# A change to a kernel

A Trainium2 kernel in Tile. Each change is traced through the code before it is run; then its result is given, and at the end why.

## The inputs

From the reference program:

~~~python
D_MODEL = 1024
BATCH = 1
SEQ = 1024
DEPTH = 2
HEAD_DIM = 64
SB_HEADS = 4
MLA_HEADS = 6
MLA_Q_RANK = 256
MLA_KV_RANK = 128
MLA_NOPE = 64
MLA_ROPE = 32
MLA_V = 64
MLA_QK = MLA_NOPE + MLA_ROPE
ROPE_THETA = 10000.0
SW_HEADS = 6
SW_KV_HEADS = 2
WINDOW = 128
REL_BUCKETS = 32
REL_MAX_DIST = 128
BLOCK = 128
D_FF = 2816
CONV_W = 3
EPS = 1e-6
NEG = -1e30
D_MIX = SB_HEADS * HEAD_DIM + MLA_HEADS * MLA_V + SW_HEADS * HEAD_DIM
IN_SPLITS = (SB_HEADS * HEAD_DIM, SB_HEADS * HEAD_DIM, SB_HEADS * HEAD_DIM,
             MLA_Q_RANK, MLA_KV_RANK, MLA_ROPE,
             SW_HEADS * HEAD_DIM, SW_KV_HEADS * HEAD_DIM, SW_KV_HEADS * HEAD_DIM)
D_IN = 3 * SB_HEADS * HEAD_DIM + MLA_Q_RANK + MLA_KV_RANK + MLA_ROPE + (SW_HEADS + 2 * SW_KV_HEADS) * HEAD_DIM
kernel_name = 'hybrid_sb_mla_swa_convffn_block'
~~~

The reference program's inputs, by name, type and shape:

~~~text
x: float32 [1, 1024, 1024]
c: float32 [1, 1024]
positions: int32 [1, 1024]
rel_table: float32 [32, 6]
norm1_g: float32 [2, 1024]
norm2_g: float32 [2, 1024]
w_ada: float32 [2, 1024, 6144]
b_ada: float32 [2, 6144]
w_in: float32 [2, 1024, 1824]
mla_cq_g: float32 [2, 256]
w_uq: float32 [2, 256, 576]
mla_ckv_g: float32 [2, 128]
w_ukv: float32 [2, 128, 768]
mla_qn_g: float32 [2, 96]
mla_kn_g: float32 [2, 96]
sw_qn_g: float32 [2, 64]
sw_kn_g: float32 [2, 64]
sw_sinks: float32 [2, 6]
w_out: float32 [2, 1024, 1024]
w_up: float32 [2, 1024, 5632]
conv_w: float32 [2, 3, 5632]
conv_b: float32 [2, 5632]
w_down: float32 [2, 2816, 1024]
~~~

## The kernel

This version passes the check below. Parts that the changes do not touch are left out, as marked.

~~~python
import math
from contextlib import ExitStack
import numpy as np
import concourse.bass as bass
import concourse.tile as tile
from concourse import bass_utils, mybir
from concourse.masks import make_identity
from concourse._compat import with_exitstack
F32 = mybir.dt.float32
F32R = mybir.dt.float32r
BF16 = mybir.dt.bfloat16
I32 = mybir.dt.int32
# ... lines 13 to 17 left out
P = 128
S = 1024
D = 1024
NB = S // P
KB = D // P
DEPTH = 2
NF = 22
# ... lines 25 to 27 left out
G2 = 11
W5 = 4
WHL = 8
WRAW = 3
HP = 60
LA_M = 3
LA_SB = 1
LA_SW = 2
KA = 4
KN = 1
C_N1, C_N2, C_BADA, C_CW, C_CB = 0, 8, 16, 64, 196
C_CQG, C_CKVG, C_QN, C_KN, C_SQ, C_SK = 240, 242, 243, 244, 245, 246
# ... lines 40 to 43 left out
def hybrid_trunk(ctx, tc, x, cT, pos, rel, w_ada, w_sbqk, w_g3, w_g1, w_g2, w_uq, w_ukv,
# ... lines 45 to 47 left out
    const = ctx.enter_context(tc.tile_pool(name="const", bufs=1))
    sml = ctx.enter_context(tc.tile_pool(name="sml", bufs=2))
    big = ctx.enter_context(tc.tile_pool(name="big", bufs=G4))
    wp = ctx.enter_context(tc.tile_pool(name="wp", bufs=WHL))
# ... lines 52 to 54 left out
    def g4(shape, dt=F32, name="g"):
        return big.tile(shape, dt, tag="g4", name=name)
    def g2(shape, dt=F32, name="h"):
        return big.tile(shape, dt, tag="g2", bufs=G2, name=name)
    def w5(shape, dt=F32, name="w"):
        return big.tile(shape, dt, tag="w5", bufs=W5, name=name)
    def psA(name="pa"):
        return ps.tile([P, S], F32, tag="A", bufs=1, name=name)
    def psB(name="pb"):
        return ps.tile([P, 512], F32, tag="B", bufs=3, name=name)
    def psD(name="pd"):
        return ps.tile([P, 512], F32, tag="D", bufs=3, name=name)
    def mm(o, lh, rh, start, stop):
        pe.matmul(o, lh, rh, start=start, stop=stop)
    def mm3(o, lh, rh, first, last):
        mm(o, lh[0], rh[0], first, False)
        mm(o, lh[0], rh[1], False, False)
        mm(o, lh[1], rh[0], False, last)
    def f(ap):
        return ap.bitcast(F32)
    ident = const.tile([P, P], F32, name="ident")
# ... lines 76 to 84 left out
    for n, (step, base, cm) in enumerate(((-1, -1, 1), (-1, 0, 1), (1, 0, -1))):
# ... lines 86 to 116 left out
    ang = g2([P, NB, 16], name="ang")
    kk = g2([P, NB, 16], name="kk")
# ... lines 119 to 125 left out
    for dst, shift in ((sinT, 0.0), (cosT, 0.25)):
# ... lines 127 to 135 left out
        last_silu.append(act.activation(dst[:], dst[:], AF.Sin))
# ... lines 137 to 139 left out
    x0 = dtile([KB, P, S], F32, "x0")
    x1 = [dtile([KB, P, 512], F32, f"x1_{X}") for X in range(2)]
    LX = [(l, X) for l in range(DEPTH) for X in range(2)]
# ... lines 143 to 149 left out
    d_mix = {(l, X, fb): dtile([P, 2, 512], F32R, f"dmix{l}{X}{fb}") for l, X in LX for fb in range(KB)}
    def dma(o, i):
        o, i = (t.bitcast(F32) if t.dtype == F32R else t for t in (o, i))
        nc.sync.dma_start(o, i)
# ... lines 154 to 161 left out
    def after(ins, prev):
        for p in prev:
            tc.add_manual_dep(ins.ins, p.ins.name, mybir.DependencyInfo(
                mybir.DependencyClass.NoSync, mybir.DependencyReason.DATA), reason="act table order")
    def split_raw(raw, shape, name, lo_eng=None, new=None, prev=()):
        new = new or (lambda n: wp.tile(shape, F32R, tag="whl", name=n))
        hi, lo = new(f"{name}_h"), new(f"{name}_l")
        after(act.copy(hi[:], raw[:]), prev)
        (lo_eng or pool).tensor_tensor(lo[:], raw[:], f(hi[:]), op=ALU.subtract)
        return hi, lo
    def split_w(dram_ap, shape, name, lo_eng=None, new=None):
        raw = wp.tile(shape, F32, tag="wraw", bufs=WRAW, name=f"{name}_r")
        dma(raw[:], dram_ap)
        return split_raw(raw, shape, name, lo_eng, new)
    def junk():
        return sml.tile([P, 256], BF16, tag="junk", bufs=1, name="junk")
    def step(cost, fn, *args):
        return (cost, lambda: fn(*args))
    def run(steps):
        for _, fn in steps:
            fn()
    def merge(main, fill):
        tm, tf = sum(c for c, _ in main), sum(c for c, _ in fill)
        out, i, am, af = [], 0, 0.0, 0.0
        for s in main:
            out.append(s)
            am += s[0]
            while i < len(fill) and af * tm <= tf * am:
                af += fill[i][0]
# ... lines 191 to 215 stand in the diff
            dve.scalar_tensor_tensor(acc[:], raw[:], sil[:, k:k + 1], acc[:],
                                     op0=ALU.mult, op1=ALU.add)
        if k == KB - 1:
            for hf in range(2):
                q = psB(f"adat{l}_{g}_{hf}")
                for j in range(4):
                    jj = hf * 4 + j
                    pe.transpose(q[:, j * P:(j + 1) * P], acc[:, jj * P:(jj + 1) * P], ident[:])
                c0 = g * 8 + hf * 4
                m = mods[l][:, c0:c0 + 4]
                dve.tensor_reduce(m, q[:].rearrange("p (a b) -> p a b", b=P), axis=AX.X, op=ALU.add)
                dve.tensor_tensor(m, m, colt[l][:, C_BADA + c0:C_BADA + c0 + 4], op=ALU.add)
                if g in (1, 4):
                    o = (0 if g == 1 else 8) + hf * 4
                    gcol = (C_N1 if g == 1 else C_N2) + hf * 4
                    dve.scalar_tensor_tensor(amod[l][:, o:o + 4], m, 1.0, colt[l][:, gcol:gcol + 4],
                                             op0=ALU.add, op1=ALU.mult)
    def ada_steps(l, gs):
        return [(0.1, lambda g=g, k=k: ada_step(l, g, k)) for g in gs for k in range(KB)]
# ... lines 235 to 237 left out
    def norm_steps(l, which, X):
        st = {}
        def sums():
            acc = g2([P, 512], name=f"nacc{l}{which}{X}")
            act.activation(acc[:], xsl(X, 0), AF.Square)
            for k in range(1, KB):
                sq = g2([P, 512], name=f"nsq{k}")
                act.activation(sq[:], xsl(X, k), AF.Square)
                dve.tensor_tensor(acc[:], acc[:], sq[:], op=ALU.add)
            q = psB(f"nms{l}{which}{X}")
            for b in range(4):
                mm(q[:, b:b + 1], acc[:, b * P:(b + 1) * P], ones[:, 0:1], True, True)
            v = sml.tile([P, 4], F32, tag="nv", name="nv")
            dve.tensor_scalar(v[:], q[:, 0:4], 1.0 / D, EPS, op0=ALU.mult, op1=ALU.add)
            rsqrt(v[:], 4)
            t = g2([P, 4, P], name="nt")
            dve.tensor_tensor(t[:], ident[:].unsqueeze(1).to_broadcast([P, 4, P]),
                              v[:].unsqueeze(2).to_broadcast([P, 4, P]), op=ALU.mult)
            r = st["r"] = psB(f"nr{l}{which}{X}")
            mm(r[:], ones[:], t[:].rearrange("p a b -> p (a b)"), True, True)
            hs[l, which, X] = ([], [])
        def pair(kp):
            hi = g4([P, 2, 512], F32R, name=f"hh{X}_{kp}")
            lo = g4([P, 2, 512], F32R, name=f"hl{X}_{kp}")
            for j in range(2):
                k = kp * 2 + j
                o = (0 if which == 1 else 8) + k
                a = amod[l][:, o:o + 1]
                o = (0 if which == 1 else 24) + k
                b = mods[l][:, o:o + 1]
                xr = g2([P, 512], name="nxr")
                dve.tensor_tensor(xr[:], xsl(X, k), st["r"][:], op=ALU.mult)
                act.activation(hi[:, j, :], xr[:], AF.Identity, scale=a, bias=b)
                if j:
                    act.activation(xr[:], xr[:], AF.Identity, scale=a, bias=b)
                else:
                    dve.tensor_scalar(xr[:], xr[:], a, b, op0=ALU.mult, op1=ALU.add)
                (dve if j else pool).tensor_tensor(lo[:, j, :], xr[:], f(hi[:, j, :]), op=ALU.subtract)
            hs[l, which, X][0].append(hi)
            hs[l, which, X][1].append(lo)
        return [(1.0, sums)] + [step(0.0, pair, kp) for kp in range(4)]
    def hslice(h, k, c0=0, n=512):
        return (h[0][k // 2][:, k % 2, c0:c0 + n], h[1][k // 2][:, k % 2, c0:c0 + n])
    def combine(o, n, targets, name):
# ... lines 282 to 284 left out
        act.copy(tmp[row0:row0 + 64, :n], o[oth:oth + 64, :n])
        for (_, ap, c, cn) in targets:
            dve.tensor_tensor(ap, o[row0:row0 + 64, c:c + cn], tmp[row0:row0 + 64, c:c + cn], op=ALU.add)
    def mix_out(l, X, fb, src):
        t = g4([P, 2, 512], F32R, name=f"mixo{fb}")
# ... lines 290 to 293 left out
    def proj(l, X):
        col, row = colt[l], rowt[l]
        st = {}
# ... lines 297 to 332 left out
        def sb_block(m):
            wh, wl = split_w(w_sbqk[l, m], [P, KB, P], f"wsb{m}", lo_eng=dve if m % 2 else pool)
# ... lines 335 to 421 left out
        def lat_w(g):
# ... lines 423 to 429 left out
        def up_proj(g, b):
            if b == 0:
                st["ssm", g] = sml.tile([P, 4, 6], F32, tag="ssm", name="ssm")
                st["q", g] = w5([P, 4, 3, 96], name=f"q{g}")
                st["k", g] = w5([P, 4, 3, 98], name=f"k{g}")
                pool.memset(st["k", g][:, :, :, 96:98], 1.0)
            if b % 2 == 0:
                st["v", g] = g4([P, 2, 3, P], F32R, name=f"v{g}_{b}")
            ssm = st["ssm", g]
            bs = slice(b * P, (b + 1) * P)
            la = [st["lat", fb] for fb in range(3)]
            q = psB(f"mq{b}_{g}")
            for k in range(2):
                mm3(q[:, :288], (la[k][:, 0, bs], la[k][:, 1, bs]), st["wq", g][k], k == 0, k == 1)
            q3 = q[:, :288].rearrange("p (h d) -> p h d", d=96)
            qd = st["q", g][:, b]
            act.copy(qd, q3)
# ... lines 447 to 449 left out
            kv = psB(f"mkv{b}_{g}")
            mm3(kv[:, :384], (la[2][:, 0, bs], la[2][:, 1, bs]), st["wkv", g], True, True)
            kv3 = kv[:, :384].rearrange("p (h d) -> p h d", d=P)
            kd = st["k", g][:, b, :, 0:64]
            act.copy(kd, kv3[:, :, 0:64])
# ... lines 455 to 458 left out
            act.copy(vd[:, :, 0:64], kv3[:, :, 64:128])
            dve.tensor_tensor(vd[:, :, 64:128], kv3[:, :, 64:128], f(vd[:, :, 0:64]), op=ALU.subtract)
            if b % 2:
                dma(d_mv[l, X, g][:, b - 1:b + 1], st["v", g][:])
        def qk_apply(g):
# ... lines 464 to 469 left out
            ts = slice(X * 4, X * 4 + 4)
# ... lines 471 to 485 left out
        def ml_operand(hd, qk):
            g, r = hd // 3, hd % 3
            src, gcol, nr, dst = ((st["q", g], C_QN, 96, d_mq), (st["k", g], C_KN, 97, d_mk))[qk]
            t = g4([97, 2, 512], F32R, name=f"mop{hd}")
            q = psB(f"mt{hd}_{qk}")
            for b in range(4):
                pe.transpose(q[0:nr, b * P:(b + 1) * P], src[:, b, r, 0:nr], ident[:])
            act.activation(t[0:nr, 0, :], q[0:nr, :], AF.Copy, scale=col[0:nr, gcol:gcol + 1])
            dve.scalar_tensor_tensor(t[0:96, 1, :], q[0:96, :], col[0:96, gcol:gcol + 1], f(t[0:96, 0, :]),
                                     op0=ALU.mult, op1=ALU.subtract)
            d = dst[l, X, hd]
            dma(d[0, 0:nr, :], t[0:nr, 0, :])
            dma(d[1, 0:96, :], t[0:96, 1, :])
        c1, c2, c3, cs = 4.2, 5.1, 3.9, 5.1
        G1 = [step(c1, tm_block, "wg1", w_g1, 416, b, ev1) for b in range(4)]
        G2 = [step(c2, tm_block, "wg2", w_g2, 512, b, ev2) for b in range(4)]
        SB = [step(cs, sb_block, m) for m in range(4)]
        G3 = [step(c3, tm_block, "wg3", w_g3, 384, b, ev3) for b in range(4)]
        lat = [step(0, lat_rstd), step(0, rope_key), step(0, lat_w, 0)]
        lat += [step(0, lat_scale, b) for b in range(4)]
        lat += [step(0.7, lat_transpose, fb) for fb in range(3)]
# ... lines 507 to 513 stand in the diff
        keyt = g4 if X else g2
        mix = {}
        sw = {}
        def sw_load(g):
            q = sw["q", g] = []
            for r in range(3):
                t = g2([P, 512], F32R, name=f"swq{r}{g}")
                dma(t[:], d_sw[l, X, r][g])
                q.append(t)
            k2 = sw["k", g] = g4([P, 640], F32R, name=f"swk{g}")
            kl = sw["kl", g] = g4([64, 640], F32R, name=f"swkl{g}")
            v = sw["v", g] = g4([P, 5, P], F32R, name=f"swv{g}")
            src = [(1, X, slice(P, 640), slice(0, 512))]
            if X:
                src.append((0, 0, slice(0, P), slice(384, 512)))
            for n, Y, ds, ss in src:
                for p in range(2):
                    dma(k2[p * 64:p * 64 + 64, ds], d_sw[l, Y, 3][g, 0:64, ss])
                dma(kl[0:64, ds], d_sw[l, Y, 3][g, 64:128, ss])
                dma(v[:, 1:5] if n else v[:, 0:1], (d_vsw[l, Y][:] if n else d_vsw[l, Y][:, 3:4])[:, :, g, :])
            t = sw["b", g] = g4([P, 3, 256], name=f"bias{g}")
            for r in range(3):
                base = tz[g * 3 + r]
                dma(t[:, r, :], bass.AP(base.tensor, base.offset + 127, [[383, P], [1, 256]]))
            if g == 0:
                for r in range(3):
                    mix[5 + r] = g2([P, 512], name=f"mix{5 + r}")
                ns = sw["ns"] = sml.tile([P, 6], F32, tag="nsink", name="nsink")
                dve.tensor_scalar(ns[:], row[:, R_SINK:R_SINK + 6], -1.0, None, op0=ALU.mult)
        def sw_front(n, g):
            head = X == 0 and n == 0
            k0 = P if head else n * P
            W, bo = (P, P) if head else (256, 0)
            st = psA(f"sw{n}_{g}")
            s = sw["s", n, g] = g4([P, 3, 256], name=f"sws{n}_{g}")
            s3 = st[:, :768].rearrange("p (r k) -> p r k", k=256)
            ks = slice(k0, k0 + 256)
            for r in range(3):
                q_ = sw["q", g][r][:, n * P:(n + 1) * P]
                mm(s3[:, r, :], q_, sw["k", g][:, ks], r != 1, False)
                mm(s3[:, r, :], q_[0:64], sw["kl", g][0:64, ks], False, r != 0)
# ... lines 555 to 558 left out
            with tc.high_priority(HP):
                dve.tensor_tensor(s[:, :, :W], s3[:, :, :W], sw["b", g][:, :, bo:bo + W], op=ALU.add)
                dve.tensor_reduce(m[:], s[:, :, :W], axis=AX.X, op=ALU.max, negate=True)
                dve.tensor_tensor(m[:], m[:], sw["ns"][:, 3 * g:3 * g + 3], op=ALU.min)
                for r in range(3):
                    act.activation(s[:, r, :W], s[:, r, :W], AF.Exp, bias=m[:, r:r + 1],
                                   accum_out=sm[:, r:r + 1])
            dve.tensor_tensor(e[:], sk, m[:], op=ALU.add)
            act.activation(e[:], e[:], AF.Exp)
# ... lines 568 to 596 stand in the diff
            q2 = g2([P, 512], F32R, name=f"sbq{hd}")
            k2 = keyt([P, LK], F32R, name=f"sbk{hd}")
            kl = keyt([64, LK], F32R, name=f"sbkl{hd}")
            v = keyt([P, 4 * (X + 1), P], F32R, name=f"sbv{hd}")
            dma(q2[:], d_sb[l, X, m][r])
            for Y in range(X + 1):
                ys = slice(Y * 512, Y * 512 + 512)
                src = d_sb[l, Y, 2 + m]
                for p in range(2):
                    dma(k2[p * 64:p * 64 + 64, ys], src[r, 0:64])
                dma(kl[:, ys], src[r, 64:128])
                dma(v[:, Y * 4:Y * 4 + 4], d_vsb[l, Y][:, :, hd, :])
            sbo[hd] = (q2, k2, kl, v)
        def sb_front(hd, u):
            q2, k2, kl, _ = sbo[hd]
            pr = []
            for i in (2 * u, 2 * u + 1):
                L = (i + 1) * P
                qs = slice((i - 4 * X) * P, (i - 4 * X) * P + P)
                st = psA(f"sb{hd}_{i}")
                for c in range(0, L, 512):
# ... lines 618 to 620 left out
                    mm(st[:, c:c + nn], q2[:, qs], k2[:, c:c + nn], True, False)
                    mm(st[:, c:c + nn], q2[0:64, qs], kl[:, c:c + nn], False, not diag)
                    if diag:
                        mm(st[:, L - P:L], identb[:], mask_strict[:], False, True)
                w = keyt([P, LK], name=f"sbw{hd}_{i}")
                a = keyt([P, LK], name=f"sba{hd}_{i}")
                with tc.high_priority(HP):
                    act.activation(a[:, :L], st[:, :L], AF.Sigmoid, scale=-1.0)
                    act.activation(w[:, :L], st[:, :L], AF.Sigmoid)
                dve.tensor_tensor_scan(a[:, 0:L][:, ::-1], a[:, 0:L][:, ::-1],
                                       one1[:].to_broadcast([P, L]), 1.0, op0=ALU.mult, op1=ALU.mult)
# ... lines 632 to 668 stand in the diff
            c = (u - 2 * X) * 256
            combine(o, 256, [(r0, mix[fb][r0:r0 + 64, c:c + 256], 0, 256)], name)
# ... lines 671 to 685 stand in the diff
            q = g4([97, 2, 512], F32R, name=f"mlq{hd}")
            kh = keyt([97, LK], F32R, name=f"mlkh{hd}")
            kl = keyt([96, LK], F32R, name=f"mlkl{hd}")
            v = w5([P, 9, P], F32R, name=f"mlv{hd}")
            pool.memset(f(v[:, 8, :]), 1.0)
            dma(q[0:96], d_mq[l, X, hd][:, 0:96, :].rearrange("a p n -> p a n"))
            for Y in range(X + 1):
                ys = slice(Y * 512, Y * 512 + 512)
                dma(kh[:, ys], d_mk[l, Y, hd][0])
                dma(kl[:, ys], d_mk[l, Y, hd][1, 0:96])
                dma(v[:, Y * 4:Y * 4 + 4], d_mv[l, Y, g][:, :, r, :])
            mlo[hd] = (q, kh, kl, v)
        def row_max(hd, i):
# ... lines 699 to 702 left out
            for c in range(0, L, 512):
                sp = psB(f"mm{hd}_{i}")
# ... lines 705 to 707 left out
                mm(sp[:, 0:nn], q[0:96, 0, i * P:(i + 1) * P], kh[0:96, c:c + nn], True, not diag)
                if diag:
                    mm(sp[:, n - P:n], identb[:], mask_causal[:], False, True)
                with tc.high_priority(HP):
                    dve.tensor_reduce(mxs[hd][:, c // 512, i:i + 1], sp[:, :n], axis=AX.X, op=ALU.max)
        def max_row(hd):
            mx = mxs[hd]
            if X:
                dve.tensor_tensor(mx[:, 0], mx[:, 0], mx[:, 1], op=ALU.max)
            q = psB(f"mr{hd}")
            for i in range(4):
# ... lines 719 to 725 stand in the diff
            i0 = max(j - 4 * X, 0)
            c0 = min(i0 * P, 256)
            sp = psB(f"ms{hd}_{j}")
            ks = slice(j * P, (j + 1) * P)
            diag = j >= 4 * X
            mm(sp[:, c0:], kh[:, ks], q[:, 0, c0:], True, False)
            mm(sp[:, c0:], kh[0:96, ks], q[0:96, 1, c0:], False, False)
            mm(sp[:, c0:], kl[:, ks], q[0:96, 0, c0:], False, not diag)
            if diag:
                mm(sp[:, i0 * P:i0 * P + P], identb[:], mask_causalT[:], False, True)
            v0 = i0 * P
            pf = sml.tile([P, 512], F32, tag="pf", bufs=2, name="pf")
            pt = mpt[hd, j] = g4([P, 2, 512], F32R, name="mpt")
            with tc.high_priority(HP):
                act.activation(pf[:, v0:], sp[:, v0:], AF.Exp)
            if j % 2:
                act.copy(pt[:, 0, v0:], pf[:, v0:])
                dve.tensor_tensor(pt[:, 1, v0:], pf[:, v0:], f(pt[:, 0, v0:]), op=ALU.subtract)
            else:
                dve.tensor_copy(pt[:, 0, v0:], pf[:, v0:])
                pool.tensor_tensor(pt[:, 1, v0:], pf[:, v0:], f(pt[:, 0, v0:]), op=ALU.subtract)
        def pv_back(hd, j):
# ... lines 748 to 750 left out
            pt = mpt.pop((hd, j))
            v = mlo[hd][3]
            vv = bass.AP(v.tensor, v.offset + j * P, [list(v.ap[0]), [(8 - j) * P, 2], [1, P]])
            for i in range(max(j - 4 * X, 0), 4):
                for part in range(2):
                    mm(o[:, i * 256:(i + 1) * 256], pt[:, part, i * P:(i + 1) * P], vv,
                       j == 0 and part == 0 and i % 2 == 0,
                       j == 4 * X + i and part == 1 and i % 2 == 1)
        def pv_out(hd):
            if hd % 2 == 0:
                mixtm[hd // 2] = g2([P, 4, P], name=f"mixtm{hd}")
            mt = mixtm[hd // 2]
            o4 = mo.pop(hd)[:].rearrange("p (a b) -> p a b", b=256)
            rs = sml.tile([P, 4], F32, tag="rs4", bufs=2, name="rs4")
            dve.reciprocal(rs[:], o4[:, :, 128])
            tmp = sml.tile([P, 4, 64], F32, tag="otmp", name="otm")
            act.copy(tmp[:], o4[:, :, 64:128])
            dve.tensor_tensor(tmp[:], o4[:, :, 0:64], tmp[:], op=ALU.add)
            dve.tensor_tensor(mt[:, :, (hd % 2) * 64:(hd % 2) * 64 + 64], tmp[:],
                              rs[:].unsqueeze(2).to_broadcast([P, 4, 64]), op=ALU.mult)
            if hd % 2:
                fb = 2 + hd // 2
                q = psB(f"mxt{fb}")
                for j in range(4):
                    pe.transpose(q[:, j * P:(j + 1) * P], mt[:, j, :], ident[:])
# ... lines 776 to 803 stand in the diff
        def load():
            xt[X] = []
            for kp in range(4):
                t = g4([P, 2, 512], name=f"x_{l}_{X}_{kp}")
                src = x0[2 * kp:2 * kp + 2, :, X * 512:X * 512 + 512] if l == 0 else x1[X][2 * kp:2 * kp + 2]
                dma(t[:], src.rearrange("k p n -> p k n"))
                xt[X].append(t)
        def weights(m):
            if m < KB:
# ... lines 813 to 819 stand in the diff
            weights(m + 1)
            wh, wl = st["w"].pop(m)
            q = psD(f"wo{m}")
            for n, k in enumerate(order):
                t = st["mix"][k]
                mm3(q[:], (wh[:, k, :], wl[:, k, :]), (t[:, 0, :], t[:, 1, :]), n == 0, n == KB - 1)
            dve.scalar_tensor_tensor(xsl(X, m), q[:], gate1[:, m:m + 1], xsl(X, m), op0=ALU.mult, op1=ALU.add)
        return [step(0, load), step(0, weights, 0)], [step(0, load_mix)] + [step(5.1, block, m) for m in range(KB)]
    def ffn(l):
        col = colt[l]
        gate2 = mods[l][:, 40:48]
        ups_all, done, wts = [], [], {}
        def up_w(n):
            if n < len(ups_all):
                (fi, X), gv = ups_all[n]
                key = fi, gv, n if n and ups_all[n - 1] != ((fi, 1 - X), gv) else n - 1
                if key not in wts:
                    wts[key] = split_w(w_up[l, gv * NF + fi], [P, KB, P], f"wu{fi}_{gv}")
                return wts[key]
        def up(n, cv):
            wh, wl = up_w(n)
            up_w(n + 1)
            e, gv = ups_all[n]
            fi, X = e
            mb = gv * NF + fi
            h = hs[l, 2, X]
            q = psD(f"up{fi}_{gv}")
            for k in range(KB):
                mm3(q[:], (wh[:, k, :], wl[:, k, :]), hslice(h, k), k == 0, k == KB - 1)
            c = cv[e, gv] = g2([P, 512], name=f"cv{fi}_{gv}")
            cw = [col[:, C_CW + j * 44 + mb:C_CW + j * 44 + mb + 1] for j in range(3)]
            act.activation(c[:], q[:], AF.Identity, scale=cw[2], bias=col[:, C_CB + mb:C_CB + mb + 1])
            dve.scalar_tensor_tensor(c[:, 1:], q[:, :511], cw[1], c[:, 1:], op0=ALU.mult, op1=ALU.add)
            dve.scalar_tensor_tensor(c[:, 2:], q[:, :510], cw[0], c[:, 2:], op0=ALU.mult, op1=ALU.add)
            if X == 0:
                dve.tensor_copy(ubound[:, mb, :], q[:, 510:512])
# ... lines 856 to 871 stand in the diff
                if fi not in wd:
                    wd[fi] = split_w(w_down[l, fi * P:(fi + 1) * P, :], [P, D], f"wd{fi}")
        def down(g, ents, wd, X, m):
            use = [e for e in g if e[1] == X]
            ms = slice(m * P, (m + 1) * P)
            q = psD(f"dn{X}_{m}")
# ... lines 878 to 901 stand in the diff
    def emit_out(X, b):
        t = g4([P, D], name=f"outt{b}")
        for kh in range(2):
            q = psD(f"outp{b}_{kh}")
            for k in range(4):
                pe.transpose(q[:, k * P:(k + 1) * P], xsl(X, kh * 4 + k)[:, b * P:(b + 1) * P], ident[:])
            (dve.tensor_copy if kh else act.copy)(t[:, kh * 512:kh * 512 + 512], q[:])
        bb = X * 4 + b
        dma(out[bb * P:(bb + 1) * P, :], t[:])
    def spill(X):
        for kp in range(4):
            dma(x1[X][2 * kp:2 * kp + 2].rearrange("k p n -> p k n"), xt[X][kp][:])
    ubound = const.tile([P, 44, 2], F32, name="ubound")
    def bias_tables():
        relt = g2([33, 6], name="relt")
        dve.memset(relt[32:33, :], 1.0)
        dma(relt[0:32, :], rel)
        oht = g2([33, 384], name="oht")
        dma(oht[:], onehot)
        rep = g4([33, 6, P], name="rep")
        dve.tensor_copy(rep[:], relt[:].unsqueeze(2).to_broadcast([33, 6, P]))
        for h in range(6):
            q = psB(f"tzp{h}")
            mm(q[:, :384], rep[:, h, :], oht[:], True, True)
            t = g2([P, 384], name="tz")
            act.copy(t[:], q[:, :384])
            dma(tz[h], t[:])
    def first_weights():
        raws = []
        for kp in range(4):
            raw = wp.tile([P, 2, 416], F32, tag="wraw", bufs=WRAW, name=f"wg1{kp}_r") if kp < WRAW else g4([P, 2, 416], name="wg1_r")
            dma(raw[:], w_g1[0, kp * 256:(kp + 1) * 256, :].rearrange("(k p) n -> p k n", p=P))
# ... lines 934 to 941 stand in the diff
        if b < 4:
            t = w5([P, KB, P], name="xT0")
            t = [t[:, 0:4], t[:, 4:8]]
        else:
            t = [g2([P, 4, P], name="xT0")[:] for _ in range(2)]
        act.activation(sqj[:], xin[b][:], AF.Square, accum_out=xss[:, b:b + 1])
        for kh in range(2):
            q = psD(f"xtp{b}_{kh}")
            for k in range(4):
                kk_ = kh * 4 + k
                pe.transpose(q[:, k * P:(k + 1) * P], xin[b][:, kk_ * P:(kk_ + 1) * P], ident[:])
            spl = act.copy(t[kh], q[:].rearrange("p (k n) -> p k n", n=P))
            dma(x0[kh * 4:kh * 4 + 4, :, b * P:(b + 1) * P].rearrange("k p n -> p k n"), t[kh])
# ... lines 955 to 959 left out
    for e in first[:8]:
        ada_step(0, *e[:2], raw=e[2])
    w1_first = [split_raw(raw, [P, 2, 416], f"wg1{kp}", pool, prev=[spl]) for kp, raw in enumerate(w1_raw)]
    for e in first[8:]:
        ada_step(0, *e[:2], raw=e[2])
    def first_half(X):
        hs[0, 1, X] = his, los = [], []
        def pair(kp):
            hi = g4([P, 2, 512], F32R, name=f"hh{X}_{kp}")
            lo = g4([P, 2, 512], F32R, name=f"hl{X}_{kp}")
            for j in range(2):
                k = kp * 2 + j
                q = psB(f"xn{k}_{X}")
                for b in range(4):
                    pe.transpose(q[:, b * P:(b + 1) * P], xin[X * 4 + b][:, k * P:(k + 1) * P], ident[:])
                a, b_ = amod[0][:, k:k + 1], mods[0][:, k:k + 1]
                xr = g2([P, 512], name="nxr")
# ... lines 977 to 981 left out
                (dve if j else pool).tensor_tensor(lo[:, j, :], xr[:], f(hi[:, j, :]), op=ALU.subtract)
            his.append(hi)
            los.append(lo)
        return [step(1.5, pair, kp) for kp in range(4)]
    NP_ = KA + KN
    for l in range(DEPTH):
        if l == 0:
            run(first_half(0))
            n1B = first_half(1)
            ada = ada_steps(0, range(2, 6))
        else:
            n1B = norm_steps(l, 1, 1)
            ada = []
        pA, pB = proj(l, 0), proj(l, 1)
        mA, mB = mixers(l, 0), mixers(l, 1)
# ... lines 997 to 1017 stand in the diff
        if l + 1 < DEPTH:
            spill(0)
            run(merge(fB[19:] + tail, norm_steps(l + 1, 1, 0)))
            spill(1)
        else:
            run(merge(fB[19:] + tail, [step(1.2, emit_out, 0, b) for b in range(4)]))
# ... lines 1024 to 1028 left out
def _layout(inp):
# ... lines 1030 to 1032 left out
    o["cT"] = A("c")[0].reshape(KB, P).T
# ... lines 1034 to 1038 left out
    part = [w_in[:, :, sp[i]:sp[i + 1]] for i in range(9)]
# ... lines 1040 to 1042 left out
    o["w_sbqk"] = mblocks(np.concatenate([part[0], part[1]], 2))
    o["w_g3"] = np.concatenate([part[2], part[8]], 2)
    o["w_g1"] = np.concatenate([part[3], part[4], part[5]], 2)
    swq = part[6].reshape(DEPTH, D, 2, 3, 64).transpose(0, 1, 3, 2, 4).reshape(DEPTH, D, 384)
    o["w_g2"] = np.concatenate([swq, part[7]], 2)
# ... lines 1048 to 1054 left out
    cb = lambda v: v.reshape(DEPTH, -1, P).transpose(0, 2, 1)
# ... lines 1056 to 1058 left out
    o["cols"] = np.concatenate(
        [cb(A("norm1_g")), cb(A("norm2_g")), cb(A("b_ada")),
         cb(A("conv_w")[:, 0]), cb(A("conv_w")[:, 1]), cb(A("conv_w")[:, 2]), cb(A("conv_b")),
         cb(A("mla_cq_g")), cb(A("mla_ckv_g")), pad96(A("mla_qn_g")), pad96(A("mla_kn_g")),
# ... lines 1063 to 1081 left out
def kernel(**inputs):
# ... lines 1083 to 1086 left out
    for n in _ORDER:
        a = lay[n]
        arrays[f"in_{n}_dram"] = a
        args.append(nc.dram_tensor(f"in_{n}_dram", a.shape, mybir.dt.from_np(a.dtype), kind="ExternalInput").ap())
# ... lines 1091 to 1095 left out
~~~

## The check

Each version is built for the chip and then run in the instruction-level simulator with its race detector on. The run must end, and the outputs must be finite and agree with the reference within bounds. A version can fail by a data race, a semaphore race, a deadlock, NaN or inf, wrong values, a read of memory that it has not written, or a refusal by the build. The simulator fills memory that was never written with NaN and refuses most reads of bytes that still belong to an earlier tile. Tile gives a tile its slot at its first write; tiles of one tag take their slots in the order in which the code first writes them, while other ready work may be reordered; a deadlock over slots is found when the kernel is built. The race detector takes semaphore waits and drains, with what follows from them, as order. Queue order serves between TensorE's matmuls and transposes, except in the row-tile case below; on another engine it does not order a compute instruction's write after an earlier compute instruction's read, whatever the distance. It also counts as data races, when nothing orders them, two engines on one PSUM bank and 32-partition quadrant, reads included; two matmuls from different row tiles of one tiling mode into one bank and quadrant; and two Pool instructions in which different Q7 cores both read or both write the same 16 partitions, the cores being counted from each operand's start partition. A wait on an engine's compute instruction covers its earlier compute instructions. Most reads of SBUF or PSUM bytes last written under another tensor's name are refused, padding included.

## Change 1, to the kernel above

~~~diff
--- before.py
+++ after.py
@@ -191,25 +191,30 @@
                 out.append(fill[i])
                 i += 1
         return out + fill[i:]
-    def pipeline(units, front, back, ahead, cf, cb):
-        out = [step(cf, front, *u) for u in units[:ahead]]
-        for n, un in enumerate(units):
-            if n + ahead < len(units):
-                out.append(step(cf, front, *units[n + ahead]))
-            out.append(step(cb, back, *un))
+    def pipeline(units, stages):
+        out = []
+        for t in range(len(units) + max(lag for _, lag, _ in stages)):
+            for fn, lag, c in stages:
+                if 0 <= t - lag < len(units):
+                    out.append(step(c, fn, *units[t - lag]))
         return out
+    def spread(base, fill, i0, i1):
+        i0, i1 = max(i0, 0), max(i1, 0)
+        return base[:i0] + [x for i in range(i0, i1 + 1) for x in
+                            [s for n, s in enumerate(fill) if i0 + n * (i1 - i0) // max(len(fill), 1) == i] + base[i:i + 1]] + base[i1 + 1:]
     mods = [const.tile([P, 48], F32, name=f"mods{l}") for l in range(DEPTH)]
     amod = [const.tile([P, 16], F32, name=f"amod{l}") for l in range(DEPTH)]
     ada_acc = {}
     def ada_load(l, g, k, own):
         raw = (g4([P, 1024], name=f"ada{l}_{g}_{k}") if own else
+               wp.tile([P, 1024], F32, tag="whl", name=f"ada{l}_{g}_{k}") if own is False else
                wp.tile([P, 1024], F32, tag="wraw", bufs=WRAW, name=f"ada{l}_{g}_{k}"))
         dma(raw[:], w_ada[l, k * P:(k + 1) * P, g * 1024:(g + 1) * 1024])
         return raw
-    def ada_step(l, g, k, own=False, raw=None):
+    def ada_step(l, g, k, own=None, raw=None):
         raw = raw or ada_load(l, g, k, own)
         if k == 0:
-            acc = ada_acc[g] = (g4 if l == 0 else w5)([P, 1024], name=f"adac{l}_{g}")
+            acc = ada_acc[g] = g4([P, 1024], name=f"adac{l}_{g}")
             dve.tensor_scalar(acc[:], raw[:], sil[:, 0:1], None, op0=ALU.mult)
         else:
             acc = ada_acc[g]
@@ -507,7 +512,7 @@
         ups = [[step(1.3, up_proj, g, b) for b in range(4)] + [step(0, qk_apply, g)] for g in range(2)]
         ops = [[step(0.8, ml_operand, 3 * g + r, qk) for r in range(3) for qk in range(2)] for g in range(2)]
         sw = [step(0, sw_rstd)] + [step(0.7, sw_operand, r) for r in range(4)]
-        return G1, G2, SB + G3, sw, lat + ups[0] + [step(0, lat_w, 1)], ops[0] + ups[1] + ops[1]
+        return G1, G2, G3 + SB, sw, lat + ups[0] + [step(0, lat_w, 1)], ops[0] + ups[1] + ops[1]
     def mixers(l, X):
         col, row = colt[l], rowt[l]
         LK = 512 * (X + 1)
@@ -568,29 +573,34 @@
             dve.tensor_tensor(sm[:], sm[:], e[:], op=ALU.add)
             dve.reciprocal(sm[:], sm[:])
             pool.tensor_tensor(s[:, :, :W], s[:, :, :W], sm[:].unsqueeze(2).to_broadcast([P, 3, W]), op=ALU.mult)
-        def sw_back(n, g):
-            head = X == 0 and n == 0
-            nk = 1 if head else 2
-            rs = slice(g * 64, g * 64 + 64)
+        def sw_mid(n, g):
             s = sw.pop(("s", n, g))
-            o = psB(f"swo{n}_{g}")
-            for kx in range(nk):
+            sw["p", n, g] = []
+            for kx in range(1 if X == 0 and n == 0 else 2):
                 tp = psB(f"swp{n}_{g}_{kx}")
                 for r in range(3):
                     pe.transpose(tp[:, r * P:(r + 1) * P], s[:, r, kx * P:(kx + 1) * P], ident[:])
                 pt = g4([P, 2, 384], F32R, name="swpt")
                 act.copy(pt[:, 0, :], tp[:, :384])
                 dve.tensor_tensor(pt[:, 1, :], tp[:, :384], f(pt[:, 0, :]), op=ALU.subtract)
-                vv = sw["v", g][:, n + kx + (1 if head else 0), :]
+                sw["p", n, g].append(pt)
+        def sw_back(n, g):
+            rs = slice(g * 64, g * 64 + 64)
+            o = psB(f"swo{n}_{g}")
+            pts = sw.pop(("p", n, g))
+            for kx, pt in enumerate(pts):
+                vv = sw["v", g][:, n + 2 - len(pts) + kx, :]
                 for part in range(2):
-                    mm(o[:, :384], vv, pt[:, part, :], kx == 0 and part == 0, kx == nk - 1 and part == 1)
+                    mm(o[:, :384], vv, pt[:, part, :], kx == 0 and part == 0, kx == len(pts) - 1 and part == 1)
             combine(o, 384, [(g * 64, mix[5 + r][rs, n * P:(n + 1) * P], r * P, P) for r in range(3)],
                     f"sw{n}_{g}")
             if (n, g) == (3, 1):
                 for r in range(3):
                     mix_out(l, X, 5 + r, mix[5 + r][:])
-        SW = pipeline([(n, g) for g in range(2) for n in range(4)], sw_front, sw_back, LA_SW, 0.7, 1.0)
-        SW = [step(0, sw_load, 0)] + SW[:6] + [step(0, sw_load, 1)] + SW[6:]
+        SW = pipeline([(n, g) for g in range(2) for n in range(4)],
+                      [(sw_front, 0, 0.7), (sw_mid, LA_SW, 0.5), (sw_back, LA_SW + 1, 0.6)])
+        SW0 = [step(0, sw_load, 0)]
+        SW = SW[:5] + [step(0, sw_load, 1)] + SW[5:]
         sbo, sb_p = {}, {}
         def sb_load(hd):
             m, r = hd // 2, hd % 2
@@ -632,37 +642,42 @@
                 pool.tensor_tensor(w[:, :L - 1], w[:, :L - 1], a[:, 1:L], op=ALU.mult)
                 pr.append(w)
             sb_p[hd, u] = pr
-        def sb_back(hd, u):
-            p0, p1 = sb_p.pop((hd, u))
+        sb_t, sb_o = {}, {}
+        def sb_mid(hd, u, j):
+            p0, p1 = sb_p[hd, u]
+            last = j == u
+            name = f"sb{hd}_{u}_{j}"
+            tp = psB(f"t_{name}")
+            pt = sb_t[hd, u, j] = g4([P, 2, 512], F32R, name=f"pt_{name}")
+            if not last:
+                order = [(2 * j, 0), (2 * j, 1), (2 * j + 1, 0), (2 * j + 1, 1)]
+                c0 = 0
+            else:
+                order = [None, (2 * j + 1, 1), (2 * j, 0), (2 * j, 1)]
+                c0 = P
+                sb_p.pop((hd, u))
+            for c, e in enumerate(order):
+                if e is not None:
+                    src = (p0, p1)[e[1]]
+                    pe.transpose(tp[:, c * P:(c + 1) * P], src[:, e[0] * P:(e[0] + 1) * P], ident[:])
+            if last:
+                pool.memset(f(pt[:, :, 0:P]), 0.0)
+            act.copy(pt[:, 0, c0:], tp[:, c0:])
+            dve.tensor_tensor(pt[:, 1, c0:], tp[:, c0:], f(pt[:, 0, c0:]), op=ALU.subtract)
+        def sb_back(hd, u, j):
             v = sbo[hd][3]
             name = f"sb{hd}_{u}"
-            o = psB(f"o_{name}")
-            first = True
-            for j in range(u + 1):
-                last = j == u
-                tp = psB(f"t_{name}_{j}")
-                pt = g4([P, 2, 512], F32R, name=f"pt_{name}_{j}")
-                if not last:
-                    order = [(2 * j, 0), (2 * j, 1), (2 * j + 1, 0), (2 * j + 1, 1)]
-                    c0 = 0
-                    kbs = (2 * j, 2 * j + 1)
-                else:
-                    order = [None, (2 * j + 1, 1), (2 * j, 0), (2 * j, 1)]
-                    c0 = P
-                    kbs = (2 * j + 1, 2 * j)
-                for c, e in enumerate(order):
-                    if e is not None:
-                        src = (p0, p1)[e[1]]
-                        pe.transpose(tp[:, c * P:(c + 1) * P], src[:, e[0] * P:(e[0] + 1) * P], ident[:])
-                if last:
-                    pool.memset(f(pt[:, :, 0:P]), 0.0)
-                act.copy(pt[:, 0, c0:], tp[:, c0:])
-                dve.tensor_tensor(pt[:, 1, c0:], tp[:, c0:], f(pt[:, 0, c0:]), op=ALU.subtract)
-                for i, kb in enumerate(kbs):
-                    for part in range(2):
-                        mm(o[:, 0:256], v[:, kb, :], pt[:, part, i * 256:(i + 1) * 256], first,
-                           last and i == 1 and part == 1)
-                        first = False
+            if j == 0:
+                sb_o[hd, u] = psB(f"o_{name}")
+            o = sb_o[hd, u]
+            pt = sb_t.pop((hd, u, j))
+            last = j == u
+            for i, kb in enumerate((2 * j + 1, 2 * j) if last else (2 * j, 2 * j + 1)):
+                for part in range(2):
+                    mm(o[:, 0:256], v[:, kb, :], pt[:, part, i * 256:(i + 1) * 256], j == i == part == 0,
+                       last and i == 1 and part == 1)
+            if not last:
+                return
             fb, r0 = hd // 2, (hd % 2) * 64
             if fb not in mix:
                 mix[fb] = g2([P, 512], name=f"mix{fb}")
@@ -671,15 +686,19 @@
             if hd % 2 and u == 2 * X + 1:
                 mix_out(l, X, fb, mix[fb][:])
         units = [(hd, u) for hd in range(4) for u in (2 * X, 2 * X + 1)]
-        SB = pipeline(units, sb_front, sb_back, LA_SB, 1.0 + X, 1.5 + 2 * X)
-        loads = [step(0, sb_load, hd) for hd in range(4)]
-        out = []
-        for n, s in enumerate(SB):
-            if n in (1, 5, 9):
-                out.append(loads[1 + n // 4])
-            out.append(s)
-        SW = SW[:-4] + loads[:1] + SW[-4:]
-        SB = out
+        SB = [step(1.0 + X, sb_front, *units[i]) for i in range(LA_SB)]
+        lag = []
+        for n, (hd, u) in enumerate(units):
+            if n in (0, 2, 4):
+                SB.append(step(0, sb_load, 1 + n // 2))
+            if n + LA_SB < len(units):
+                SB.append(step(1.0 + X, sb_front, *units[n + LA_SB]))
+            for j in range(u + 1):
+                SB.append(step(0.4, sb_mid, hd, u, j))
+                SB += lag
+                lag = [step(0.5, sb_back, hd, u, j)]
+        SB += lag
+        SW = SW[:-4] + [step(0, sb_load, 0)] + SW[-4:]
         mlo, mxs, mo, mixtm, mpt = {}, {}, {}, {}, {}
         def ml_load(hd):
             g, r = hd // 3, hd % 3
@@ -719,7 +738,7 @@
                 pe.transpose(q[0:1, i * P:(i + 1) * P], mx[:, 0, i:i + 1], ident[:])
             act.activation(mlo[hd][0][96:97, 0, :], q[0:1, :], AF.Copy, scale=-1.0)
         def head_front(hd):
-            return ([step(0, ml_load, hd)] if hd else []) + ([step(0.3 + 0.25 * X, row_max, hd, i) for i in range(4)] +
+            return ([step(0.3 + 0.25 * X, row_max, hd, i) for i in range(4)] +
                     [step(0.2, max_row, hd)])
         def pv_front(hd, j):
             q, kh, kl, _ = mlo[hd]
@@ -776,28 +795,28 @@
                 t = g4([P, 2, 512], F32R, name=f"mixo{fb}")
                 act.copy(t[:, 0, :], q[:])
                 dve.tensor_tensor(t[:, 1, :], q[:], f(t[:, 0, :]), op=ALU.subtract)
-                dma(d_mix[l, X, fb][:], t[:])
+                if fb < 4:
+                    dma(d_mix[l, X, fb][:], t[:])
+                else:
+                    last_mix[X] = t
         nj = 4 * X + 4
         allseq = [(hd, j) for hd in range(6) for j in range(nj)]
         fronts = [step(0.5, pv_front, *e) for e in allseq]
-        SB = SB[:-4] + [step(0, ml_load, 0)] + SB[-4:]
-        ML = head_front(0) + fronts[:LA_M]
-        for hd in range(6):
-            steps = []
-            for j in range(nj):
-                n = hd * nj + j
-                main = []
-                if n + LA_M < len(fronts):
-                    main.append(fronts[n + LA_M])
-                main.append(step(0.8, pv_back, hd, j))
-                if j == nj - 1:
-                    main.append(step(0.3, pv_out, hd))
-                steps.append(main)
-            fill = head_front(hd + 1) if hd < 5 else []
-            cut = nj - LA_M
-            ML += merge([s for m_ in steps[:cut] for s in m_], fill)
-            ML += [s for m_ in steps[cut:] for s in m_]
-        return SW, SB, ML
+        pv = []
+        for n, e in enumerate(allseq):
+            if n + LA_M < len(allseq):
+                pv.append(fronts[n + LA_M])
+            pv.append(step(0.8, pv_back, *e))
+            if e[1] == nj - 1:
+                pv.append(step(0.3, pv_out, e[0]))
+        per = 2 * nj + 1
+        for hd in range(5, 0, -1):
+            i1 = hd * per - 2 * LA_M - 3
+            pv = spread(pv, head_front(hd), i1 - 8, i1)
+            pv = spread(pv, [step(0, ml_load, hd)], i1 - 12, i1 - 12)
+        SB = SB[:-6] + [step(0, ml_load, 0)] + SB[-6:]
+        return SW0, SW, SB, head_front(0) + fronts[:LA_M] + pv
+    last_mix = {}
     def out_proj(l, X):
         st = {"w": {}, "mix": {}}
         gate1 = mods[l][:, 16:24]
@@ -813,7 +832,8 @@
                 st["w"][m] = split_w(w_out[l, m], [P, KB, P], f"wo{m}", lo_eng=dve if m % 2 else pool)
         order = (5, 6, 7, 0, 1, 2, 3, 4)
         def load_mix():
-            for fb in order:
+            st["mix"][4] = last_mix[X]
+            for fb in order[:-1]:
                 t = st["mix"][fb] = g4([P, 2, 512], F32R, name=f"mixi{fb}")
                 dma(t[:], d_mix[l, X, fb][:])
         def block(m):
@@ -856,16 +876,18 @@
             else:
                 dve.scalar_tensor_tensor(c[:, 0:2], ubound[:, mb, :], cw[0], c[:, 0:2], op0=ALU.mult, op1=ALU.add)
                 dve.scalar_tensor_tensor(c[:, 0:1], ubound[:, mb, 1:2], cw[1], c[:, 0:1], op0=ALU.mult, op1=ALU.add)
-        def glu(g, cv, ents):
+        def glu(g, cv, ents, joint):
             for e in g:
                 act.activation(cv[e, 0][:], cv[e, 0][:], AF.Silu)
-            for e in g:
+            if joint:
+                pair = [w5([P, 2, 512], F32R, name=f"a{g[0][0]}") for _ in range(2)]
+            for n, e in enumerate(g):
                 v = cv[e, 1]
                 dve.tensor_tensor(v[:], cv[e, 0][:], v[:], op=ALU.mult)
-                ah = g2([P, 512], F32R, name=f"ah{e[0]}")
-                al = g2([P, 512], F32R, name=f"al{e[0]}")
-                act.copy(ah[:], v[:])
-                pool.tensor_tensor(al[:], v[:], f(ah[:]), op=ALU.subtract)
+                ah, al = ([t[:, n] for t in pair] if joint else
+                          [g2([P, 512], F32R, name=f"a{e[0]}")[:] for _ in range(2)])
+                act.copy(ah, v[:])
+                pool.tensor_tensor(al, v[:], f(ah), op=ALU.subtract)
                 ents[e] = ah, al
         def down_w(g, wd):
             for fi, _ in g:
@@ -878,24 +900,31 @@
             for n, e in enumerate(use):
                 wh, wl = wd[e[0]]
                 ah, al = ents[e]
-                mm3(q[:], (wh[:, ms], wl[:, ms]), (ah[:], al[:]), n == 0, n == len(use) - 1)
+                mm3(q[:], (wh[:, ms], wl[:, ms]), (ah, al), n == 0, n == len(use) - 1)
             dve.scalar_tensor_tensor(xsl(X, m), q[:], gate2[:, m:m + 1], xsl(X, m), op0=ALU.mult, op1=ALU.add)
         def downs(g, ents):
             wd = {}
             Xs = sorted({e[1] for e in g})
-            c = 0.65 * len(g) / len(Xs)
+            c = 1.3
             return [step(0, down_w, g, wd)] + [step(c, down, g, ents, wd, X, m) for X in Xs for m in range(KB)]
         pend = []
         def group(g):
-            joint = g[0][1] != g[1][1]
+            joint = len(g) == 4
             n0 = len(ups_all)
             cv, ents = {}, {}
-            ups_all.extend([(e, gv) for gv in range(2) for e in g] if joint else
-                           [(e, gv) for e in g for gv in range(2)])
-            ups = [step(5.1, up, n0 + i, cv) for i in range(4)]
+            if joint:
+                ups_all.extend((e, gv) for h2 in (g[:2], g[2:]) for gv in range(2) for e in h2)
+            else:
+                ups_all.extend((e, gv) for e in g for gv in range(2))
+            ups = [step(5.1, up, n0 + i, cv) for i in range(2 * len(g))]
+            if joint:
+                ups.insert(4, step(0, glu, g[:2], cv, ents, True))
+                ups.append(step(0, glu, g[2:], cv, ents, True))
+            else:
+                ups.append(step(0, glu, g, cv, ents, False))
             prev = pend.pop() if pend else []
             pend.append(downs(g, ents))
-            return ups[:1] + prev[:1] + ups[1:2] + prev[1:] + ups[2:] + [step(0, glu, g, cv, ents)]
+            return ups[:1] + prev[:1] + ups[1:2] + prev[1:] + ups[2:]
         def flush():
             return pend.pop()
         return group, flush, up_w
@@ -934,8 +963,7 @@
             raws.append(raw)
         return raws
     w1_raw = first_weights()
-    first = [(g, k, ada_load(0, g, k, True)) for k in range(KB) for g in (0, 1)][:14]
-    first += [(g, 7, None) for g in (0, 1)]
+    first = [(g, k, ada_load(0, g, k, k >= 4)) for k in range(KB) for g in (0, 1)]
     sqj = g4([P, D], BF16, name="xsq")
     xss = sml.tile([P, NB], F32, tag="xss", bufs=1, name="xss")
     for b in range(NB):
@@ -997,21 +1025,20 @@
         oA, oB = out_proj(l, 0), out_proj(l, 1)
         group, flush, up_w = ffn(l)
         fA = [s for p in range(NP_) for s in group([(2 * p, 0), (2 * p + 1, 0)])]
-        fJ = [s for fi in range(2 * NP_, NF) for s in group([(fi, 0), (fi, 1)])]
+        fJ = [s for fi in range(2 * NP_, NF, 2) for s in group([(fi + i, X) for i in range(2) for X in range(2)])]
         fB = [s for p in range(NP_) for s in group([(2 * p, 1), (2 * p + 1, 1)])]
         tail = flush()
         main = pA[0] + ([step(0, bias_tables)] if l == 0 else []) + merge(pA[1] + pA[2], pA[4])
         run(merge(main, ada[:12]))
-        run(merge(pA[5] + pA[3], n1B))
-        main = pB[0] + pB[1] + merge(pB[2], pB[3])
-        run(merge(merge(main, mA[0] + mA[1] + mA[2]), ada[12:]))
-        run(oA[0])
-        run(merge(oA[1], mB[0]))
-        run(merge(norm_steps(l, 2, 0), pB[4] + pB[5]))
+        run(merge(pA[3] + mA[0] + pA[5], n1B))
+        main = pB[0] + pB[1] + merge(pB[2][:4], pB[3]) + pB[2][4:]
+        att = merge(mA[1] + mA[2] + mA[3], ada[12:])
+        run(merge(main[:-2], att) + oA[0] + mB[0] + main[-2:])
+        run(merge(oA[1], pB[4]))
+        run(merge(norm_steps(l, 2, 0), merge(pB[5], mB[1])))
         nw = len(fA) * KA // NP_
-        run(merge(fA[:nw], mB[1] + mB[2]))
-        run(oB[0])
-        run(merge(oB[1], []))
+        run(merge(fA[:nw - 3], mB[2] + mB[3]) + oB[0] + fA[nw - 3:nw])
+        run(oB[1])
         run(merge(fA[nw:], norm_steps(l, 2, 1)))
         run(merge(fJ, ada_steps(1, range(6)) if l == 0 else []))
         run(fB[:19])
~~~

### Trace

1. Hunks in order.
 - `pipeline` becomes staged and `spread` is new. `ada_load` gains a `whl` branch, and every `ada_step` accumulator moves to tag `g4`.
 - `proj` returns `G3 + SB`.
 - SW splits into front, mid and back. SB splits into `sb_mid` and `sb_back` per j, with `o` (tag B) kept across steps.
 - `ml_load` leaves `head_front`. Mix block 4 stays in SBUF as `last_mix[X]`. ML is ordered by `spread`.
 - `load_mix` takes block 4 from SBUF. `glu` puts joint outputs into `w5` pairs, and joint groups have four entries.
 - `first` loads 8 raws in `whl` and 8 in `g4`. The layer schedule is reordered.

2. `ada_load(0, g, k, k >= 4)`: k = 0..3 with g = 0, 1 gives 8 tiles of 4096 bytes in `whl`, and WHL = 8. The next `whl` users are the 8 hi/lo tiles of `w1_first`. Do the raws free first? `for e in first[:8]` reads exactly those eight before `split_raw`. The accumulators they need are g4 tiles, where loads dropped from 16 to 8. Later calls use `own=None` and reach `wraw`. Closed.

3. SW trips. The list is f0, f1, f2, m0, f3, m1, b0, f4, and so on. `SW[:5]` ends at f3, so `sw_load(1)` precedes f4, the first unit with g = 1. For the head unit `len(pts)` = 1 gives v index 0+2-1+0 = 1, as before. At n = 3 the indices are 3 and 4, inside the 5 blocks of v. The last trip b7 calls `mix_out` after every combine.

4. SB with X = 0: front(0,0), load 1, front(0,1), mid(0,0,0), then load 2 and later backs. Load 1 precedes front(1,0). For u = 1: mid j=0, mid j=1, back j=0, back j=1. The start flag `j == i == part == 0` is true only for the first matmul into `o`, and it covers columns 0:256. The last pt has columns 0:P zeroed by Pool and P: written by ScalarE and VectorE. The kb order (2j+1, 2j) matches the transposes. `sb_p.pop` comes at the last mid, after `p0, p1` are bound.

5. Could `o` held across steps starve tag B, which has 3 slots? Each mid needs one transient tile and the next unit's `o` opens after the previous `combine`, so two are needed. The norm's `r` is not held during SB. During mB[1] it is held, but SW mid and back each use one transient tile at a time. Closed.

6. g2 at front(0,1), X = 0: two heads hold 8, w0 and w1 make 10, a is 11, and w would be the twelfth. Does it stick? `sb_mid(0,0,0)` reads w0 and w1 and takes only g4 and tag B, so it can run and free them. `mix` comes later, at the last back.

7. ML with X = 0, nj = 4, per = 9. For hd=1, i1 = 0: load 1 and head_front(1) land ahead of base[0]. For hd=2, i1 = 9 and the load clamps to 0. For hd=3 the load goes to 6, hd=4 to 15, hd=5 to 24. Insertion runs from hd=5 down to 1, so an insertion shifts later items only backwards, leaving fronts after their `max_row`. The first front of head hd sits at hd·per-7, and head_front ends before hd·per-9. Row 96 of q is therefore written before any matmul reads it.

8. `w5` has 4 slots. At load 3 (index 6) heads 0..3 are live, exactly 4. Load 4 at 15 follows pv_out(0) at 8, and load 5 at 24 follows pv_out(1) at 17. The g2 need of these heads is at most 8 plus `mixtm`, 9 of 11. With X = 1, per = 17, load 2 is at 13 and three heads are live. Closed.

9. Joint group, fi = 10: ups_all order is (10,0),(10,1) with gv 0, the same with gv 1, then fi = 11. Keys pair n with n-1, so both X share weights. `glu` comes after four ups and again after eight, with cv filled for its two entries. Each takes 2 `w5` tiles, 4 per group. All 16 downs of the previous group stand before `ups[2:]`, hence before the next glu. The last range value 20 gives fi 20 and 21. The `whl` count at down_w is 2 + 4 + 2 = 8.

10. First fB group: u0, down_w, u1, 16 downs = 19 steps, matching `fB[:19]`. Thus `spill(0)` and `emit_out` see finished X = 0. For fA, length 5 + 4·14 = 61 and nw = 48; `fA[45:48]` is u3, glu, u0, with oB[0] before them.

11. Moved reads. mA[0] follows pA[3]; `d_vsw` was written by G3 in pA[2]. mB[0] stands after `main[:-2]`, which holds G3 and all of pB[3]; only two sb_blocks remain, and mB's SB reads `d_sb` much later. `last_mix[X]` is stored by pv_out(5), before load_mix in oA[1] or oB[1]. `d_mix[..4]` is then neither written nor read. gate1 (g=2) comes from ada[:8].

12. g4 in fJ: xt holds 8 tiles and the two hs sets hold 16, so 24. The layer-1 accumulator now adds one, 25. Is there a 25th slot? G4 is in left-out lines. The old opening used 16 raws, one wg1 raw, sqj, perhaps 8 xin and two accumulators, up to 28, though drainable in 24. The visible other tags take about 85 KiB of 208 KiB, so 25 or 26 slots of 4 KiB are plausible. With only 24, the accumulator would block, raws would fill `wraw`, and the up weights behind them would stop. No printed line decides this.

13. Engines and memory: Pool touches only SBUF (`pt`, `al`); PSUM reads are by ScalarE and VectorE. The Trainium skill's PSUM page says groups open in one bank and quadrant must not both clear the written bits; `o` and `tp` are separate bank tiles, so the split groups remain whole.

14. Values, flags and first writes hold on the printed lines. The riskiest new access is the g4 accumulator in fJ, whose closing constant is left out. The other close counts, `w5` at 4 and `whl` at 8, fit. The forecast is a pass, with a slot deadlock as the main alternative.

Verdict before the run: it passes the check (chance of passing: 70 in 100).

### Result

The version passed the check.

## Why change 1 passed

A near version produced NaN or inf:

~~~text
NonfiniteError: dvsw01_198 has 65536 nan elements, 100%
~~~

From that version to this one:

~~~diff
--- before.py
+++ after.py
@@ -513,5 +513,5 @@
         ops = [[step(0.8, ml_operand, 3 * g + r, qk) for r in range(3) for qk in range(2)] for g in range(2)]
         sw = [step(0, sw_rstd)] + [step(0.7, sw_operand, r) for r in range(4)]
-        return G1, G2, SB + G3, sw, lat + ups[0] + [step(0, lat_w, 1)], ops[0] + ups[1] + ops[1]
+        return G1, G2, G3 + SB, sw, lat + ups[0] + [step(0, lat_w, 1)], ops[0] + ups[1] + ops[1]
     def mixers(l, X):
         col, row = colt[l], rowt[l]
@@ -1032,5 +1032,5 @@
         run(merge(main, ada[:12]))
         run(merge(pA[3] + mA[0] + pA[5], n1B))
-        main = pB[0] + pB[1] + merge(pB[2], pB[3])
+        main = pB[0] + pB[1] + merge(pB[2][:4], pB[3]) + pB[2][4:]
         att = merge(mA[1] + mA[2] + mA[3], ada[12:])
         run(merge(main[:-2], att) + oA[0] + mB[0] + main[-2:])
~~~

The easiest place to break was the early `mB[0]`, whose only step is `sw_load(0)`. It reads `d_vsw[l, 1]`, which the G3 blocks write, yet two steps of `main` now run after it in `run(merge(main[:-2], att) + oA[0] + mB[0] + main[-2:])`.

`return G1, G2, G3 + SB` with `merge(pB[2][:4], pB[3]) + pB[2][4:]` puts all four G3 blocks and the whole of `pB[3]` ahead of `sw_load(0)`. The two held back are `sb_block` 2 and 3. Their likely destination, `d_sb`, is first read by `sb_load`, in the later `mB[1]`.

In the near version `pB[2]` was `SB + G3`. With costs 4·5.1 + 4·3.9 = 36 against 2.8, `merge` places its last fill step after G3 block 1, so `main[-2:]` was G3 blocks 2 and 3. The load was traced before them. The message names `dvsw01`, and 65536 is 128·4·128, one g slice of the four blocks. All of it being NaN suggests that the store is issued by the last block; `ev3` is left out. The rule comes from the code and the message: a DRAM read traced before its writer gets no dependency on it, and unwritten memory is NaN.

On a chip. No chip run of this version is shown, and a pass in the simulator leaves that open.

The trace in hindsight. The forecast was right. Step 11 decided it: `main[:-2]` holds G3 and all of `pB[3]`, though it did not work out the merge.

Step 1, "every `ada_step` accumulator moves to tag `g4`": layer 0 already used `g4`; only layer 1 moves from `w5`.

Step 4, "then load 2 and later backs": at X = 0, front(1,0), both mids of (0,1), back(0,0,0) and back(0,1,0) precede load 2.

Step 9, "All 16 downs of the previous group": the first joint group follows a single-X group with 8.

Step 12 rested on the unprinted `G4` and an unproven opening count; the pass settles that doubt about 25 slots. Step 14 ranked that doubt as riskiest, above the moved load that the near version shows breaking.

To carry over. When a schedule runs a load before the last steps of a producer list, work out which steps the slice holds back after any merge, and check that none of them writes the DRAM tensor that the load reads.
